# A change to a kernel

A Trainium2 kernel in Tile for eight cores. Each change is traced through the code before it is run; then its result is given, and at the end why.

## The inputs

From the reference program:

~~~python
D_MODEL = 1024
BATCH = 1
SEQ = 1024
DEPTH = 1
N_META = 16
D_MIX = D_MODEL
N_HEADS = 8
QK_NOPE = 64
QK_ROPE = 32
QK_HEAD = QK_NOPE + QK_ROPE
V_HEAD = 64
D_ATTN = N_HEADS * V_HEAD
Q_LORA = 384
KV_LORA = 256
D_RNN = D_MIX - D_ATTN
RNN_BLOCKS = 8
RNN_BW = D_RNN // RNN_BLOCKS
CONV_W = 4
CONV_PAD = (2, 1)
LRU_C = 8.0
ROPE_THETA = 10000.0
Q_BLOCK = 128
OFF_CQ = Q_LORA
OFF_CKV = OFF_CQ + KV_LORA
OFF_KR = OFF_CKV + QK_ROPE
OFF_XR = OFF_KR + D_RNN
IN_COLS = OFF_XR + D_RNN
D_FF = int(math.ceil(8 * D_MODEL / 3 / 256) * 256)
EPS = 1e-6
kernel_name = "hymba_mla_rglru_hybrid_encoder"
_drawn_inputs = setup_float32
def setup_float32(seed: int = 0) -> dict:
    key = jax.random.key(0)
    ks = iter(jax.random.split(key, 40))
    L = DEPTH
    f32 = jnp.float32
    def nrm(shape, fan_in):
        return jax.random.normal(next(ks), shape, f32) * (fan_in ** -0.5)
    def gain(shape):
        return 1.0 + 0.02 * jax.random.normal(next(ks), shape, f32)
    def bias(shape):
        return 0.01 * jax.random.normal(next(ks), shape, f32)
    x = jax.random.normal(next(ks), (BATCH, SEQ, D_MODEL), f32)
    meta_tokens = jax.random.normal(next(ks), (N_META, D_MODEL), f32)
    u = jax.random.uniform(next(ks), (L, 2, D_RNN), f32, 0.9, 0.999)
    s = u ** (1.0 / LRU_C)
    lru_lambda = jnp.log(s) - jnp.log1p(-s)
    return {
        "x": x,
        "meta_tokens": meta_tokens,
        "ln1_g": gain((L, D_MODEL)),
        "w_in": nrm((L, D_MODEL, IN_COLS), D_MODEL),
        "q_a_norm_g": gain((L, Q_LORA)),
        "w_uq": nrm((L, Q_LORA, N_HEADS * QK_HEAD), Q_LORA),
        "kv_a_norm_g": gain((L, KV_LORA)),
        "w_ukv": nrm((L, KV_LORA, N_HEADS * (QK_NOPE + V_HEAD)), KV_LORA),
        "q_norm_g": gain((L, QK_HEAD)),
        "k_norm_g": gain((L, QK_HEAD)),
        "conv_w": nrm((L, CONV_W, D_RNN), CONV_W),
        "conv_b": bias((L, D_RNN)),
        "lru_wa": nrm((L, 2, RNN_BLOCKS, RNN_BW, RNN_BW), RNN_BW),
        "lru_ba": bias((L, 2, D_RNN)),
        "lru_wi": nrm((L, 2, RNN_BLOCKS, RNN_BW, RNN_BW), RNN_BW),
        "lru_bi": bias((L, 2, D_RNN)),
        "lru_lambda": lru_lambda,
        "attn_out_g": gain((L, D_ATTN)),
        "rnn_out_g": gain((L, D_RNN)),
        "w_out": nrm((L, D_MIX, D_MODEL), D_MIX),
        "ln2_g": gain((L, D_MODEL)),
        "w_gate": nrm((L, D_MODEL, D_FF), D_MODEL),
        "w_up": nrm((L, D_MODEL, D_FF), D_MODEL),
        "w_down": nrm((L, D_FF, D_MODEL), D_FF),
    }
def setup_float32(seed=0):
    import zlib
    import numpy as np
    out = dict(_drawn_inputs(seed))
    spreads = {}
    factors = {'ln1_g': 2.73,
     'q_a_norm_g': 4.87,
     'kv_a_norm_g': 3.191,
     'q_norm_g': 4.743,
     'k_norm_g': 4.92,
     'lru_ba': 32.994,
     'lru_bi': 29.932,
     'attn_out_g': 60.043,
     'rnn_out_g': 64.973,
     'ln2_g': 14.891}
    for name, (base, spread) in spreads.items():
        noise = np.random.default_rng([zlib.crc32(name.encode()), seed]).standard_normal(out[name].shape)
        drawn = base * np.exp(spread * noise) if base else spread * noise
        out[name] = __import__('jax').numpy.asarray(drawn.astype(out[name].dtype))
    for name, factor in factors.items():
        out[name] = (out[name] * factor).astype(out[name].dtype)
    return out
def setup_inputs():
    return {k: jnp.asarray(v).astype(jnp.bfloat16) for k, v in setup_float32(0).items()}
~~~

## The kernel

This version passes the check below. Parts that the changes do not touch are left out, as marked.

~~~python
import numpy as np
import concourse.bass as bass
from concourse import mybir
BF = mybir.dt.bfloat16
F32 = mybir.dt.float32
F32R = mybir.dt.float32r
A = mybir.ActivationFunctionType
O = mybir.AluOpType
AX = mybir.AxisListType
E = mybir.EngineType
EPS = 1e-6
GROUPS = [list(range(8))]
NM = 16
T = 1040
W8 = ("core_a", "core_b", "hbm")
def input_shard_spec():
    return {
        "x": (None, W8, None),
        "conv_w": (None, None, W8),
        "conv_b": (None, W8),
        "lru_wa": (None, None, W8, None, None),
        "lru_wi": (None, None, W8, None, None),
        "lru_ba": (None, None, W8),
        "lru_bi": (None, None, W8),
        "lru_lambda": (None, None, W8),
    }
def rope_table():
    half = 16
    freqs = (1.0 / (np.float32(10000.0) ** (np.arange(half, dtype=np.float32) / np.float32(half)))).astype(np.float32)
    ang = (np.arange(T, dtype=np.float32)[:, None] * freqs[None, :]).astype(np.float32).astype(np.float64)
    c, s = np.cos(ang), np.sin(ang)
    return np.concatenate([c, c, -s, s], axis=1).astype(np.float32)
def kernel(tc, ins, outs):
# ... lines 34 to 36 left out
    rope_d = nc.inline_tensor(rope_table(), name="rope_tab")
    def link(ins_, *deps, sync=True):
        c = mybir.DependencyClass.Sync if sync else mybir.DependencyClass.NoSync
        for d in deps:
            tc.add_manual_dep(ins_.ins, d.ins.name, mybir.DependencyInfo(c, mybir.DependencyReason.DATA),
                              reason="order")
    def coll(dst, src, rearrange=None, repeat=None, stream=None):
        with tc.collective(replica_groups=GROUPS, shared_outs=[dst], sems=1, stream=stream) as cc:
            (recv,) = cc.sems
            inc = cc.remote_dma_broadcast_einops(dst, src, remote_sem=recv, rearrange=rearrange, repeat=repeat)
            cc.wait_inc(recv, inc, acquire=[dst])
    def bc(ap, n):
        return ap.unsqueeze(len(ap.shape)).to_broadcast(list(ap.shape) + [n])
    def rowb(ap, n):
        return ap.unsqueeze(1).to_broadcast([ap.shape[0], n, ap.shape[1]])
    DEPTH = 3
    streamed = []
    def stream_load(dst, src, *deps):
        d = sp.dma_start(out=dst, in_=src)
        if len(streamed) >= DEPTH:
            link(d, streamed[-DEPTH])
        link(d, *deps)
        streamed.append(d)
        return d
# ... lines 61 to 64 left out
    w_in = ins["w_in"][0].rearrange("(k p) n -> p k n", p=128)
# ... lines 66 to 68 left out
    class Space:
        def __init__(self, a, b):
            self.a, self.b = a, b
        def tile(self, shape, dt, name, bufs=1, tag=None):
            size = int(np.prod(shape[1:])) * mybir.dt.size(dt)
            size = -(-size // 32) * 32 * bufs
            busy = sorted((o, o + n) for (o, n, a, b) in placed if a <= self.b and self.a <= b)
            off = 0
            for (lo_, hi_) in busy:
                if lo_ - off >= size:
                    break
                off = max(off, hi_)
            if tag is None or tag not in tags:
                placed.append((off, size, self.a, self.b))
                if tag is not None:
                    tags[tag] = off
            else:
                off = tags[tag]
            return sb.tile(shape, dt, name=name, bufs=bufs, offset=off, **({"tag": tag} if tag else {}))
    tags = {}
    kp, p1, pa, px, pf = Space(1, 3), Space(1, 1), Space(1, 2), Space(2, 2), Space(3, 3)
# ... lines 90 to 94 left out
    ):
        def bank(b, n=1, dt=F32):
            c = n * (512 if dt == F32 else 1024)
            return pp.tile([128, c], dt, name=f"bank{b}", bufs=1, offset=2048 * b)
        wff = [kp.tile([128, 2, 8, 256], BF, name=f"wff{i}") for i in range(7)]
        wo = kp.tile([128, 8, 1024], BF, name="wo")
        xt = kp.tile([128, 1024], BF, name="xt")
        identb = kp.tile([128, 128], BF, name="identb")
        cst1 = kp.tile([128, 8], F32, name="cst1")
        cst = kp.tile([128, 12], F32, name="cst")
        cst2 = kp.tile([128, 16], F32, name="cst2")
        cstq = kp.tile([96, 2], F32, name="cstq")
        gate = kp.tile([128, 512], BF, name="gate")
        gw = kp.tile([128, 512], F32, name="gw")
        gu = kp.tile([128, 512], F32, name="gu")
        st = kp.tile([128, 80], F32, name="st")
        s3 = kp.tile([128, 16], F32, name="s3")
        mhalf = kp.tile([128, 8], F32, name="mhalf")
        ones_f = kp.tile([128, 128], F32, name="ones_f")
        identf = kp.tile([128, 128], F32, name="identf")
        wrm = kp.tile([128, 512], BF, name="wrm")
        rcvy = kp.tile([128, 8, 64], BF, name="rcvy")
        rcva = kp.tile([128, 8, 64], BF, name="rcva")
        sndy = kp.tile([128, 8, 64], BF, name="sndy")
        snda = kp.tile([128, 8, 64], BF, name="snda")
        QA, KVA, BA, BI, CW, CB = 0, 3, 5, 6, 7, 11
        MIXG, LN2 = 0, 8
        rcvk = pa.tile([128, 8, 129], F32, name="rcvk")
        rcvq = pa.tile([128, 8, 96], F32, name="rcvq")
        km = pa.tile([16, 96], F32, name="km")
        vm = pa.tile([16, 65], BF, name="vm")
        qT = pa.tile([97, 1024], F32R, name="qT")
        kT = pa.tile([97, T], F32R, name="kT")
        negm = pa.tile([128, 8], F32, name="negm")
        rn = pa.tile([128, 8], F32, name="rn")
        aa = pa.tile([128, T], F32, name="aa")
        ti = pa.tile([128, T], F32, name="ti")
        tr = pa.tile([128, T], F32, name="tr")
        th = pa.tile([128, T], F32, name="th")
        hh = pa.tile([128, T], BF, name="hh")
        hr = pa.tile([128, 1024], BF, name="hr")
        selr = pa.tile([128, 2, 64], BF, name="selr")
        rcvx = p1.tile([128, 8, 64], BF, name="rcvx")
        XR = p1.tile([128, 1044], BF, name="XR")
        WA = p1.tile([128, 128], BF, name="WA")
        WI = p1.tile([128, 128], BF, name="WI")
        dcv = p1.tile([128, 5, 128], BF, name="dcv")
        xc = p1.tile([128, T], BF, name="xc")
        sndk = p1.tile([128, 8, 129], F32, name="sndk")
        sndq = p1.tile([128, 8, 96], F32, name="sndq")
        sndx = p1.tile([128, 8, 64], BF, name="sndx")
        mt = p1.tile([16, 1024], BF, name="mt")
        wc = p1.tile([128, 8, 672], BF, name="wc")
        wx = p1.tile([128, 8, 512], BF, name="wx")
        wgt = p1.tile([128, 8, 512], BF, name="wgt")
        wuq = p1.tile([128, 3, 768], BF, name="wuq")
        wukv = p1.tile([128, 2, 1024], BF, name="wukv")
        wukvo = p1.tile([128, 2, 128], BF, name="wukvo")
        wxo = p1.tile([128, 8, 128], BF, name="wxo")
        stg1 = p1.tile([8, 128], BF, name="stg1")
        stg = p1.tile([12, 128], BF, name="stg")
        stg2 = p1.tile([16, 128], BF, name="stg2")
        stgq = p1.tile([2, 96], BF, name="stgq")
        lamc = p1.tile([128, 1], BF, name="lamc")
        wab = p1.tile([128, 2, 64], BF, name="wab")
        rt = p1.tile([128, 64], F32, name="rt")
        rtm = p1.tile([16, 64], F32, name="rtm")
        gqk = p1.tile([128, 2, 32], F32, name="gqk")
        cw5 = p1.tile([128, 5], F32, name="cw5")
        onesb = p1.tile([128, 1], BF, name="onesb")
        junk = p1.tile([128, 1024], BF, name="junk")
        hi = p1.tile([128, 8, 128], BF, name="hi")
        lo = p1.tile([128, 8, 128], BF, name="lo")
        him = p1.tile([128, 8, 16], BF, name="him")
        sqc = p1.tile([128, 5, 128], BF, name="sqc")
        chi = p1.tile([128, 5, 128], BF, name="chi")
        clo = p1.tile([128, 5, 128], BF, name="clo")
        chm = p1.tile([128, 2, 16], BF, name="chm")
        sqm = p1.tile([128, 2, 16], BF, name="sqm")
        qcs = p1.tile([128, 64], F32, name="qcs")
        kcs = p1.tile([128, 64], F32, name="kcs")
        kcm = p1.tile([16, 64], F32, name="kcm")
        kmr = p1.tile([16, 64], F32, name="kmr")
        sm_ = p1.tile([16, 16], F32, name="sm_")
        krs = p1.tile([128, 32], F32, name="krs")
        krb = p1.tile([128, 32], F32, name="krb")
        sk = p1.tile([128, 8, 64], F32, name="sk")
        sq = p1.tile([128, 8, 96], F32, name="sq")
        rB = p1.tile([128, 8, 32], F32, name="rB")
        qrs = p1.tile([128, 8, 32], F32, name="qrs")
# ... lines 185 to 191 left out
        pid = sp.partition_id()
# ... lines 193 to 205 left out
        for i in range(2):
            sp.dma_start(out=wc[:, 4 * i:4 * i + 4, 0:384], in_=w_in[:, 4 * i:4 * i + 4, 0:384])
        sp.dma_start(out=rt[:], in_=rope_d[bass.ds(pid * 128 + NM, 128), :])
        sp.dma_start(out=rtm[:], in_=rope_d[0:16, :])
        sp.dma_start(out=wuq[:], in_=w_uq)
        sp.dma_start(out=wab[:, 0, :], in_=ins["lru_wa"][0, :, 0].rearrange("d i j -> (d i) j"))
        sp.dma_start(out=wab[:, 1, :], in_=ins["lru_wi"][0, :, 0].rearrange("d i j -> (d i) j"))
        stream_load(wxo[:, :, 0:64], w_in[:, :, bass.ds(pid * 64 + 672, 64)])
        stream_load(wukvo[:], w_ukv[:, :, bass.ds(pid * 128, 128)])
        sp.dma_start(out=stg2[0:4, :], in_=row("attn_out_g").rearrange("(r f) -> r f", f=128))
        sp.dma_start(out=stg2[4:8, :], in_=row("rnn_out_g").rearrange("(r f) -> r f", f=128))
        sp.dma_start(out=stg2[8:16, :], in_=row("ln2_g").rearrange("(r f) -> r f", f=128))
        for i in range(4):
            stream_load(wgt[:, 2 * i:2 * i + 2, :], w_in[:, 2 * i:2 * i + 2, 1184:1696])
        for k in range(8):
            stream_load(wo[:, (k + 4) % 8, :], wo_d[:, (k + 4) % 8, :])
        def load_ff(tile_, ci):
            for g, src in enumerate((wg_d, wu_d)):
                for h in range(2):
                    stream_load(tile_[:, g, 4 * h:4 * h + 4, :], src[:, 4 * h:4 * h + 4, 256 * ci:256 * ci + 256])
        for ci in range(7):
# ... lines 227 to 244 left out
        for d in range(2):
            s = slice(64 * d, 64 * d + 64)
            pool.tensor_copy(selr[s, d, :], identb[s, s])
        def warm(n, cols=512, b=3):
            ps = bank(b)
            for _ in range(n):
                pe.matmul(ps[:, 0:cols], wrm[:, 0:128], wrm[:, 0:cols], start=True, stop=True)
# ... lines 252 to 260 left out
        e1, rx = st[:, 0:1], st[:, 2:3]
# ... lines 262 to 278 left out
        dve.tensor_copy(cst[:], cps[:, 0:12])
        def c_tile(j, col, g, b):
            ps = bank(b)[:, 0:128]
            i = 0
            for src in (hi, lo):
                for k in range(8):
                    pe.matmul(ps, wc[:, k, col:col + 128], src[:, k, :], start=i == 0, stop=i == 15)
                    i += 1
            act.activation(chi[:, j, :], ps, A.Copy, scale=cst[:, g:g + 1])
            dve.scalar_tensor_tensor(clo[:, j, :], ps, cst[:, g:g + 1], chi[:, j, :], O.mult, O.subtract)
            act.activation(sqc[:, j, :], ps, A.Square)
        c_tile(3, 384, KVA, 4)
        c_tile(4, 512, KVA + 1, 5)
        pool.tensor_scalar(rn[:, 1:2], rn[:, 0:1], 4.0, None, O.mult)
        pool.tensor_scalar(rn[:, 2:3], rn[:, 0:1], -4.0, None, O.mult)
        pool.tensor_scalar(rn[:, 3:5], cst[:, BA:BA + 2], 0.5, None, O.mult)
        dve.tensor_copy(cw5[0:64, 0:4], cst[0:64, CW:CW + 4])
        dve.tensor_copy(cw5[64:128, 1:5], cst[64:128, CW:CW + 4][:, ::-1])
        sm = bank(7)
        i = 0
        for src in (hi, lo):
            for k in range(8):
                pe.matmul(sm[:, 0:32], src[:, k, :], wc[:, k, 640:672], start=i == 0, stop=i == 15)
                i += 1
        act.activation(junk[0:16, :], mt[:], A.Square, accum_out=st[0:16, 1:2])
# ... lines 304 to 313 left out
        kvv = kvp[:].rearrange("p (h d) -> p h d", h=8)
        def rope_tab(dst, src, gi, n):
            pool.tensor_tensor(dst[:, 0:32], src[:, 0:32], gqk[0:n, gi, :], O.mult)
            pool.tensor_tensor(dst[:, 32:48], src[:, 32:48], gqk[0:n, gi, 16:32], O.mult)
            pool.tensor_tensor(dst[:, 48:64], src[:, 48:64], gqk[0:n, gi, 0:16], O.mult)
        te, ix, Ek, rk = st[:, 4:5], st[:, 5:6], st[:, 6:7], st[:, 7:8]
# ... lines 320 to 327 left out
        dve.tensor_scalar(uk, kss, ix, 1.0 / 96, O.mult, O.mult)
        dve.tensor_scalar(uk, uk, EPS, Ek, O.add, O.mult)
        gps_ = bank(6)
        for i in range(2):
            pe.matmul(gps_[:, 32 * i:32 * i + 32], identb[0:2, i:i + 1].to_broadcast([2, 128]), stgq[:, 64:96],
                      start=True, stop=True)
        dve.tensor_copy(gqk[:], gps_[:, 0:64].rearrange("p (i f) -> p i f", i=2))
        ssn, sn = st[:, 16:24], st[:, 24:32]
        for b in range(2):
            hs = slice(4 * b, 4 * b + 4)
            act.activation(sk[:, hs, :], kvv[:, hs, 0:64], A.Square)
            dve.tensor_reduce(ssn[:, hs], sk[:, hs, :], AX.X, O.add)
        dve.tensor_scalar(ssn, ssn, 1.0 / 96, uk, O.mult, O.add)
        pool.tensor_copy(wxo[:, :, 64:128], wxo[:, :, 0:64])
        rope_tab(kcs, rt, 1, 128)
        pool.tensor_tensor(sn, ssn, mhalf[:], O.pow)
        dve.tensor_scalar(mt[:], mt[:], st[0:16, 3:4], None, O.mult)
        c_tile(0, 0, QA, 4)
        c_tile(1, 128, QA + 1, 5)
        mps = bank(1, 1, BF)[:, 0:128].rearrange("p (k t) -> p k t", k=8)
        for k in range(8):
            pe.transpose(mps[:, k, :], mt[:, 128 * k:128 * k + 128], identb[0:16, 0:16])
        dve.tensor_tensor(him[:], mps[:], bc(cst1[:, 0:8], 16), O.mult)
        xtp = bank(0, 1, BF)
        for b in range(8):
            pe.transpose(xtp[0:64, 128 * b:128 * b + 128], rcvx[:, b, :], identb[:])
        c_tile(2, 256, QA + 2, 4)
        act.copy(XR[64:128, 2:1026], xtp[0:64, :][:, ::-1])
        dve.tensor_scalar(gk, Ek, rk, rx, O.mult, O.mult)
        dve.tensor_tensor(krb[:, 0:16], sm[:, 16:32], kcs[:, 32:48], O.mult)
        dve.tensor_tensor(krb[:, 16:32], sm[:, 0:16], kcs[:, 48:64], O.mult)
        dve.tensor_tensor(krs[:], sm[:, 0:32], kcs[:, 0:32], O.mult)
        dve.tensor_tensor(krs[:], krs[:], krb[:], O.add)
        dve.tensor_scalar(krs[:], krs[:], gk, None, O.mult)
        dve.tensor_tensor(sndk[:, :, 0:64], kvv[:, :, 0:64], bc(sn, 64), O.mult)
        pool.tensor_tensor(sndk[:, :, 64:96], rowb(krs[:], 8), bc(sn, 32), O.mult)
        act.activation(sndk[:].bitcast(BF)[:, :, 192:256], kvv[:, :, 64:128], A.Copy, scale=rk)
        xm = bank(1)
        for k in range(8):
            pe.matmul(xm[:, 0:16], wxo[:, k, :], him[:, k, :], start=k == 0, stop=k == 7)
        qps = []
        for h, b in enumerate((5, 6)):
            qp = bank(b)[:, 0:384]
# ... lines 371 to 375 left out
            if h == 0:
                for j in range(3):
                    pe.matmul(sm[:, 64:65], sqc[:, j, :], onesb[:], start=j == 0, stop=j == 2)
            qps.append(qp.rearrange("p (h d) -> p h d", h=4))
        coll(rcvk[:], sndk[:], rearrange="R p S f -> S p R f")
        rope_tab(qcs, rt, 0, 128)
        dve.tensor_copy(XR[0:64, 18:1042], xtp[0:64, :])
        for o in range(5):
            dve.tensor_scalar(dcv[:, o, :], identb[:], cw5[:, o:o + 1], None, O.mult)
        dve.tensor_copy(XR[0:64, 2:18], xm[0:64, 0:16])
        dve.tensor_copy(XR[64:128, 1026:1042], xm[64:128, 0:16][:, ::-1])
        chunks = [(0, 348), (348, 348), (696, 344)]
        def conv(ci):
            c0, n = chunks[ci]
            cp = bank(4 if ci == 1 else 0)
            for o in range(5):
                pe.matmul(cp[:, 0:n], dcv[:, o, :], XR[:, c0 + o:c0 + o + n], start=o == 0, stop=o == 4)
            dve.tensor_scalar(xc[:, c0:c0 + n], cp[:, 0:n], cst[:, CB:CB + 1], None, O.add)
        def gates(ci):
            c0, n = chunks[ci]
            s = slice(c0, c0 + n)
            rp, ip = bank(1), bank(3)
            pe.matmul(rp[:, 0:n], WA[:], xc[:, s], start=True, stop=True)
            pe.matmul(ip[:, 0:n], WI[:], xc[:, s], start=True, stop=True)
            act.activation(tr[:, s], rp[:, 0:n], A.Tanh, scale=0.5, bias=rn[:, 3:4])
            act.activation(ti[:, s], ip[:, 0:n], A.Tanh, scale=0.5, bias=rn[:, 4:5])
            act.activation(aa[:, s], tr[:, s], A.Exp, scale=rn[:, 2:3], bias=rn[:, 2:3])
            act.activation(th[:, s], tr[:, s], A.Tanh, scale=rn[:, 1:2], bias=rn[:, 1:2])
        def gates2(ci):
            c0, n = chunks[ci]
            s = slice(c0, c0 + n)
            dve.scalar_tensor_tensor(ti[:, s], ti[:, s], 1.0, xc[:, s], O.add, O.mult)
            dve.scalar_tensor_tensor(th[:, s], tr[:, s], 1.0, th[:, s], O.add, O.mult)
        def asq(ci):
            c0, n = chunks[ci]
            s = slice(c0, c0 + n)
            pool.tensor_tensor(tr[:, s], aa[:, s], aa[:, s], O.mult)
        def k_half(h):
            kt_ps = bank(2)
            for r in range(4):
                pe.transpose(kt_ps[0:96, 128 * r:128 * r + 128], rcvk[:, 4 * h + r, 0:96], identf[:])
            dve.tensor_scalar(kT[0:96, 512 * h:512 * h + 512], kt_ps[0:96, :], cstq[:, 1:2], None, O.mult)
        bq = st[:, 11:12]
        ssq, rq = st[:, 32:40], st[:, 40:48]
        def q_sums(b):
            hs = slice(4 * b, 4 * b + 4)
            qv = qps[b]
            act.activation(sq[:, hs, :], qv, A.Square)
            dve.tensor_tensor(rB[:, hs, 0:16], qv[:, :, 80:96], rowb(qcs[:, 32:48], 4), O.mult)
            dve.tensor_tensor(rB[:, hs, 16:32], qv[:, :, 64:80], rowb(qcs[:, 48:64], 4), O.mult)
            dve.tensor_tensor(qrs[:, hs, :], qv[:, :, 64:96], rowb(qcs[:, 0:32], 4), O.mult)
            dve.tensor_reduce(ssq[:, hs], sq[:, hs, :], AX.X, O.add)
            dve.tensor_scalar(ssq[:, hs], ssq[:, hs], 1.0 / 96, bq, O.mult, O.add)
            pool.tensor_tensor(rq[:, hs], ssq[:, hs], mhalf[:, 0:4], O.pow)
            dve.tensor_tensor(qrs[:, hs, :], qrs[:, hs, :], rB[:, hs, :], O.add)
        def q_out(b):
            hs = slice(4 * b, 4 * b + 4)
            dve.tensor_tensor(sndq[:, hs, 0:64], qps[b][:, :, 0:64], bc(rq[:, hs], 64), O.mult)
            if b == 0:
                dve.tensor_tensor(sndq[:, hs, 64:96], qrs[:, hs, :], bc(rq[:, hs], 32), O.mult)
            else:
                pool.tensor_tensor(sndq[:, hs, 64:96], qrs[:, hs, :], bc(rq[:, hs], 32), O.mult)
        dve.tensor_scalar(bq, sm[:, 64:65], 1.0 / 384, te, O.mult, O.add)
        dve.tensor_scalar(bq, bq, EPS, None, O.mult)
        for d in range(2):
            s = slice(64 * d, 64 * d + 64)
            pool.tensor_copy(WA[s, s], wab[s, 0, :])
            pool.tensor_copy(WI[s, s], wab[s, 1, :])
        q_sums(0)
        conv(0)
        gates(0)
        conv(1)
        q_sums(1)
        q_out(0)
        gates(1)
        conv(2)
        q_out(1)
        coll(rcvq[:], sndq[:], rearrange="R p S f -> S p R f")
        cqs = bank(4, 1, BF)
        pe.transpose(cqs[0:96, 0:2], stgq[:], identb[0:2, 0:2])
        dve.tensor_copy(cstq[:], cqs[0:96, 0:2])
        dve.memset(cstq[64:96, :], 1.0)
        for j in range(2):
            for k in range(8):
                pe.matmul(sm[:, 128 + 16 * j:144 + 16 * j], wc[:, k, 384 + 128 * j:512 + 128 * j], him[:, k, :],
                          start=k == 0, stop=k == 7)
        for k in range(8):
            pe.matmul(sm[0:16, 192:224], him[:, k, :], wc[:, k, 640:672], start=k == 0, stop=k == 7)
        cm = sm[:, 128:160].rearrange("p (j t) -> p j t", j=2)
        dve.tensor_tensor(chm[:], cm, bc(cst[:, KVA:KVA + 2], 16), O.mult)
        act.activation(sqm[:], cm, A.Square)
        asq(0)
        pool.tensor_copy(kT[96:97, 0:1024], ones_f[0:1, 0:1].to_broadcast([1, 1024]))
        pool.tensor_copy(kT[96:97, 1024:T], ones_f[0:1, 0:16])
        k_half(0)
        for j in range(2):
            pe.matmul(sm[0:16, 224:225], sqm[:, j, :], onesb[:], start=j == 0, stop=j == 1)
        for j in range(2):
            pe.matmul(sm[0:16, 320:448], chm[:, j, :], wukvo[:, j, :], start=j == 0, stop=j == 1)
        gates(2)
        mE = sm_[:, 0:1]
        mk = sm[0:16, 320:448]
        mr = sm[0:16, 192:224]
        act.activation(junk[0:16, 32:64], mr, A.Square, accum_out=sm_[:, 2:3])
        act.activation(junk[0:16, 64:128], mk[:, 0:64], A.Square, accum_out=sm_[:, 3:4])
        rope_tab(kcm, rtm, 1, 16)
        asq(1)
        dve.tensor_scalar(mE, sm[0:16, 224:225], 1.0 / 256, EPS, O.mult, O.add)
        k_half(1)
        gates2(0)
        dve.tensor_scalar(sm_[:, 2:3], sm_[:, 2:3], 1.0 / 96, EPS, O.mult, O.add)
        dve.tensor_tensor(sm_[:, 2:3], sm_[:, 2:3], mE, O.mult)
        dve.tensor_scalar(sm_[:, 1:2], sm_[:, 3:4], 1.0 / 96, sm_[:, 2:3], O.mult, O.add)
        pool.tensor_tensor(sm_[:, 4:6], sm_[:, 0:2], mhalf[0:16, 0:2], O.pow)
        dve.tensor_tensor(kmr[:, 0:32], mr, kcm[:, 0:32], O.mult)
        dve.tensor_tensor(kmr[:, 32:48], sm[0:16, 208:224], kcm[:, 32:48], O.mult)
        dve.tensor_tensor(kmr[:, 48:64], sm[0:16, 192:208], kcm[:, 48:64], O.mult)
        dve.tensor_tensor(kmr[:, 0:32], kmr[:, 0:32], kmr[:, 32:64], O.add)
        gp = bank(0)
        for k in range(8):
            pe.matmul(gp[:], hi[:, k, :], wgt[:, k, :], start=k == 0, stop=k == 7)
        asq(2)
        gates2(1)
        dve.tensor_scalar(sm_[:, 6:7], sm_[:, 0:1], sm_[:, 4:5], sm_[:, 5:6], O.mult, O.mult)
        dve.tensor_scalar(km[:, 0:64], mk[:, 0:64], sm_[:, 5:6], None, O.mult)
        dve.tensor_scalar(km[:, 64:96], kmr[:, 0:32], sm_[:, 6:7], None, O.mult)
        dve.tensor_scalar(vm[:, 0:64], mk[:, 64:128], sm_[:, 4:5], None, O.mult)
        pe.transpose(sm[0:96, 448:464], km[:], identf[0:16, 0:16])
        dve.tensor_scalar(kT[0:96, 1024:T], sm[0:96, 448:464], cstq[:, 1:2], None, O.mult)
        dve.tensor_scalar(gu[:], gp[:], rx, None, O.mult)
        gates2(2)
        vv = rcvk[:].bitcast(BF)[:, :, 192:257]
        qt = {}
        def q_transpose(c):
            if c < 2:
                qt[c] = bank(5 + c)
            p_ = qt[c % 2][0:96, 256 * (c // 2):256 * (c // 2) + 256]
            for i in range(2):
                pe.transpose(p_[:, 128 * i:128 * i + 128], rcvq[:, 2 * c + i, 0:96], identf[:])
            (dve.tensor_scalar(qT[0:96, 256 * c:256 * c + 256], p_, cstq[:, 0:1], None, O.mult) if c < 2 else
             act.activation(qT[0:96, 256 * c:256 * c + 256], p_, A.Copy, scale=cstq[:, 0:1]))
        aux = {}
        def scores(j, b):
            s_ = bank(b, 2)
            for h in range(2):
                pe.matmul(s_[:, 512 * h:512 * h + 512], qT[0:96, 128 * j:128 * j + 128],
                          kT[0:96, 512 * h:512 * h + 512], start=True, stop=True)
            dve.tensor_reduce(negm[:, j:j + 1], s_[:], AX.X, O.max, negate=True)
        def meta_scores(c):
            aux[c] = bank(5)
            for i in range(2):
                j = 2 * c + i
                pe.matmul(aux[c][:, 256 + 16 * i:272 + 16 * i], qT[0:96, 128 * j:128 * j + 128], kT[0:96, 1024:T],
                          start=True, stop=True)
        def max_row(c):
            nm2 = pa.tile([128, 2], F32, name="nm2", tag="nm2", bufs=2)
            dve.tensor_reduce(nm2[:], aux[c][:, 256:288].rearrange("p (j m) -> p j m", j=2), AX.X, O.max, negate=True)
            dve.tensor_tensor(nm2[:], negm[:, 2 * c:2 * c + 2], nm2[:], O.min)
            for i in range(2):
                pe.transpose(aux[c][0:1, 128 * i:128 * i + 128], nm2[:, i:i + 1], identf[:])
            act.copy(qT[96:97, 256 * c:256 * c + 256], aux[c][0:1, 0:256])
        P = {}
        def expo(c, t):
            if t == 0:
                P[c] = pa.tile([128, 9, 256], BF, name="P", tag="P", bufs=2)
            qs = slice(256 * c, 256 * c + 256)
            s_ps = bank(4 if (t // 2 + c) % 2 else 6)
            m = 2 if t < 8 else 1
            n = 128 if t < 8 else 16
            for i in range(m):
                pe.matmul(s_ps[0:n, 256 * i:256 * i + 256], kT[:, 128 * (t + i):128 * (t + i) + n], qT[:, qs],
                          start=True, stop=True)
            act.activation(P[c][0:n, t:t + m, :], s_ps[0:n, 0:256 * m].rearrange("p (i q) -> p i q", i=m), A.Exp,
                           scale=96.0 ** -0.5)
        def pv(c):
            op = bank(7)
            for i in range(2):
                for t in range(9):
                    n = 128 if t < 8 else 16
                    pe.matmul(op[:, 65 * i:65 * i + 65], P[c][0:n, t, 128 * i:128 * i + 128],
                              vv[:, t, :] if t < 8 else vm[:], start=t == 0, stop=t == 8)
            ov = op[:, 0:130].rearrange("p (j d) -> p j d", j=2)
            rc = pa.tile([128, 2], F32, name="rc", tag="rc", bufs=2)
            dve.reciprocal(rc[:], ov[:, :, 64])
            dve.tensor_tensor(snda[:, 2 * c:2 * c + 2, :], ov[:, :, 0:64], bc(rc[:], 64), O.mult)
        q_transpose(0)
        q_transpose(1)
        act.activation(tr[:], th[:], A.Sqrt, scale=0.25)
        scores(0, 2)
        q_transpose(2)
        scores(1, 0)
        q_transpose(3)
        meta_scores(0)
        for c in range(4):
            max_row(c)
            if c < 3:
                scores(2 * c + 2, 2)
            expo(c, 0)
            expo(c, 2)
            if c < 3:
                scores(2 * c + 3, 0)
                meta_scores(c + 1)
            if c:
                pv(c - 1)
            if c < 3:
                c0, n = chunks[c]
                s = slice(c0, c0 + n)
                pool.tensor_tensor(ti[:, s], ti[:, s], tr[:, s], O.mult)
                dve.tensor_tensor_scan(hh[:, s], aa[:, s], ti[:, s], 0.0 if c == 0 else hh[:, c0 - 1:c0], O.mult, O.add)
            expo(c, 4)
            expo(c, 6)
            expo(c, 8)
            if c == 0:
                pool.tensor_tensor(gw[:], gu[:], gu[:], O.mult)
                pool.tensor_scalar(gw[:], gw[:], 0.044715, 1.0, O.mult, O.add)
                pool.tensor_tensor(gw[:], gw[:], gu[:], O.mult)
            if c == 1:
                act.activation(gw[:], gw[:], A.Tanh, scale=0.7978845608028654)
            if c == 2:
                pool.tensor_copy(hr[64:128, :], hh[64:128, 0:1024][:, ::-1])
                pool.tensor_scalar(gw[:], gw[:], 0.5, 0.5, O.mult, O.add)
                pool.tensor_tensor(gate[:], gw[:], gu[:], O.mult)
        yp = bank(0)
        for b in range(8):
            pe.matmul(yp[:, 64 * b:64 * b + 64], hh[:, 16 + 128 * b:144 + 128 * b], selr[:, 0, :], start=True, stop=False)
            pe.matmul(yp[:, 64 * b:64 * b + 64], hr[:, 128 * b:128 * b + 128], selr[:, 1, :], start=False, stop=True)
        dve.tensor_copy(sndy[:], yp[:].rearrange("p (b c) -> p b c", b=8))
        coll(rcvy[:], sndy[:], rearrange="R p S f -> S p R f")
        pv(3)
        coll(rcva[:], snda[:], rearrange="R p S f -> S p R f")
        cps2 = bank(4, 1, BF)
        pe.transpose(cps2[:, 0:16], stg2[:], identb[0:16, 0:16])
        dve.tensor_copy(cst2[:], cps2[:, 0:16])
        wffb = [pw.tile([128, 2, 8, 256], BF, name=f"wffb{i}") for i in range(4)]
        wd = [pw.tile([128, 22, 256], BF, name=f"wd{i}") for i in range(2)]
        for ci in range(7, 11):
            load_ff(wffb[ci - 7], ci)
        wff += wffb
        def load_wd(tile_, g):
            for (a, b) in ((0, 6), (6, 12), (12, 18), (18, 22)):
                stream_load(tile_[:, a:b, :], wd_d[:, a:b, 256 * g:256 * g + 256])
        for g in range(2):
            load_wd(wd[g], g)
        wd2 = [pf.tile([128, 22, 256], BF, name=f"wd{i}") for i in (2, 3)]
# ... lines 620 to 622 left out
        yb = pf.tile([128, 512], BF, name="yb")
        jk = pf.tile([128, 1024], BF, name="jk")
        xR = pf.tile([128, 1024], F32, name="xR")
        mT = pf.tile([128, 8, 128], BF, name="mT")
        hb = pf.tile([128, 1024], BF, name="hb")
        hT = pf.tile([128, 8, 128], BF, name="hT")
        h2 = pf.tile([128, 1024], F32, name="h2")
        rbm = pf.tile([128, 128], F32, name="rbm")
        rb = pf.tile([128, 128], F32, name="rb")
        actT = pf.tile([128, 22, 128], BF, name="actT")
        fin = pf.tile([128, 4, 256], BF, name="fin")
        gat = [pf.tile([128, 8, 256], BF, name=f"gat{i}") for i in range(4)]
        av = rcva[:].rearrange("p s c -> p (s c)")
        dve.tensor_tensor(yb[:], rcvy[:].rearrange("p s c -> p (s c)"), gate[:], O.mult)
        def mixed(src, col, k0, bt, bp):
            tp = bank(bt, 1, BF)[:, 0:512].rearrange("p (s t) -> p s t", s=4)
            for k in range(4):
# ... lines 640 to 676 left out
        for ci in range(11):
# ... lines 678 to 690 left out
            t1 = pf.tile([128, 2, 128], F32, name="t1", tag="t1", bufs=2)
            t2 = pf.tile([128, 2, 128], F32, name="t2", tag="t2", bufs=2)
# ... lines 693 to 696 left out
        ov = out[0].rearrange("(r p) n -> p r n", p=128)
# ... lines 698 to 709 left out
~~~

## The check

Each version is built for the chip and then run in the instruction-level simulator with its race detector on. The run must end, and the outputs must be finite and agree with the reference within bounds. A version can fail by a data race, a semaphore race, a deadlock, NaN or inf, wrong values, a read of memory that it has not written, or a refusal by the build. The simulator fills memory that was never written with NaN and refuses most reads of bytes that still belong to an earlier tile. Tile gives a tile its slot at its first write; tiles of one tag take their slots in the order in which the code first writes them, while other ready work may be reordered; a deadlock over slots is found when the kernel is built.

## Change 1, to the kernel above

~~~diff
--- before.py
+++ after.py
@@ -210,7 +210,8 @@
         sp.dma_start(out=wuq[:], in_=w_uq)
         sp.dma_start(out=wab[:, 0, :], in_=ins["lru_wa"][0, :, 0].rearrange("d i j -> (d i) j"))
         sp.dma_start(out=wab[:, 1, :], in_=ins["lru_wi"][0, :, 0].rearrange("d i j -> (d i) j"))
-        stream_load(wxo[:, :, 0:64], w_in[:, :, bass.ds(pid * 64 + 672, 64)])
+        for h in range(2):
+            stream_load(wxo[:, :, 64 * h:64 * h + 64], w_in[:, :, bass.ds(pid * 64 + 672, 64)])
         stream_load(wukvo[:], w_ukv[:, :, bass.ds(pid * 128, 128)])
         sp.dma_start(out=stg2[0:4, :], in_=row("attn_out_g").rearrange("(r f) -> r f", f=128))
         sp.dma_start(out=stg2[4:8, :], in_=row("rnn_out_g").rearrange("(r f) -> r f", f=128))
@@ -294,6 +295,8 @@
         pool.tensor_scalar(rn[:, 3:5], cst[:, BA:BA + 2], 0.5, None, O.mult)
         dve.tensor_copy(cw5[0:64, 0:4], cst[0:64, CW:CW + 4])
         dve.tensor_copy(cw5[64:128, 1:5], cst[64:128, CW:CW + 4][:, ::-1])
+        for o in range(5):
+            dve.tensor_scalar(dcv[:, o, :], identb[:], cw5[:, o:o + 1], None, O.mult)
         sm = bank(7)
         i = 0
         for src in (hi, lo):
@@ -332,14 +335,14 @@
             pe.matmul(gps_[:, 32 * i:32 * i + 32], identb[0:2, i:i + 1].to_broadcast([2, 128]), stgq[:, 64:96],
                       start=True, stop=True)
         dve.tensor_copy(gqk[:], gps_[:, 0:64].rearrange("p (i f) -> p i f", i=2))
+        rope_tab(kcs, rt, 1, 128)
         ssn, sn = st[:, 16:24], st[:, 24:32]
         for b in range(2):
             hs = slice(4 * b, 4 * b + 4)
             act.activation(sk[:, hs, :], kvv[:, hs, 0:64], A.Square)
             dve.tensor_reduce(ssn[:, hs], sk[:, hs, :], AX.X, O.add)
+        act.activation(sndk[:].bitcast(BF)[:, :, 192:256], kvv[:, :, 64:128], A.Copy, scale=rk)
         dve.tensor_scalar(ssn, ssn, 1.0 / 96, uk, O.mult, O.add)
-        pool.tensor_copy(wxo[:, :, 64:128], wxo[:, :, 0:64])
-        rope_tab(kcs, rt, 1, 128)
         pool.tensor_tensor(sn, ssn, mhalf[:], O.pow)
         dve.tensor_scalar(mt[:], mt[:], st[0:16, 3:4], None, O.mult)
         c_tile(0, 0, QA, 4)
@@ -351,20 +354,23 @@
         xtp = bank(0, 1, BF)
         for b in range(8):
             pe.transpose(xtp[0:64, 128 * b:128 * b + 128], rcvx[:, b, :], identb[:])
-        c_tile(2, 256, QA + 2, 4)
         act.copy(XR[64:128, 2:1026], xtp[0:64, :][:, ::-1])
+        dve.tensor_copy(XR[0:64, 18:1042], xtp[0:64, :])
         dve.tensor_scalar(gk, Ek, rk, rx, O.mult, O.mult)
         dve.tensor_tensor(krb[:, 0:16], sm[:, 16:32], kcs[:, 32:48], O.mult)
         dve.tensor_tensor(krb[:, 16:32], sm[:, 0:16], kcs[:, 48:64], O.mult)
         dve.tensor_tensor(krs[:], sm[:, 0:32], kcs[:, 0:32], O.mult)
         dve.tensor_tensor(krs[:], krs[:], krb[:], O.add)
         dve.tensor_scalar(krs[:], krs[:], gk, None, O.mult)
+        c_tile(2, 256, QA + 2, 4)
         dve.tensor_tensor(sndk[:, :, 0:64], kvv[:, :, 0:64], bc(sn, 64), O.mult)
         pool.tensor_tensor(sndk[:, :, 64:96], rowb(krs[:], 8), bc(sn, 32), O.mult)
-        act.activation(sndk[:].bitcast(BF)[:, :, 192:256], kvv[:, :, 64:128], A.Copy, scale=rk)
-        xm = bank(1)
-        for k in range(8):
-            pe.matmul(xm[:, 0:16], wxo[:, k, :], him[:, k, :], start=k == 0, stop=k == 7)
+        coll(rcvk[:], sndk[:], rearrange="R p S f -> S p R f")
+        rope_tab(qcs, rt, 0, 128)
+        for d in range(2):
+            s = slice(64 * d, 64 * d + 64)
+            pool.tensor_copy(WA[s, s], wab[s, 0, :])
+            pool.tensor_copy(WI[s, s], wab[s, 1, :])
         qps = []
         for h, b in enumerate((5, 6)):
             qp = bank(b)[:, 0:384]
@@ -377,13 +383,18 @@
                 for j in range(3):
                     pe.matmul(sm[:, 64:65], sqc[:, j, :], onesb[:], start=j == 0, stop=j == 2)
             qps.append(qp.rearrange("p (h d) -> p h d", h=4))
-        coll(rcvk[:], sndk[:], rearrange="R p S f -> S p R f")
-        rope_tab(qcs, rt, 0, 128)
-        dve.tensor_copy(XR[0:64, 18:1042], xtp[0:64, :])
-        for o in range(5):
-            dve.tensor_scalar(dcv[:, o, :], identb[:], cw5[:, o:o + 1], None, O.mult)
-        dve.tensor_copy(XR[0:64, 2:18], xm[0:64, 0:16])
-        dve.tensor_copy(XR[64:128, 1026:1042], xm[64:128, 0:16][:, ::-1])
+        xm = bank(1)
+        for k in range(8):
+            pe.matmul(xm[:, 0:16], wxo[:, k, :], him[:, k, :], start=k == 0, stop=k == 7)
+        cqs = bank(4, 1, BF)
+        pe.transpose(cqs[0:96, 0:2], stgq[:], identb[0:2, 0:2])
+        for j in range(2):
+            for k in range(8):
+                pe.matmul(sm[:, 128 + 16 * j:144 + 16 * j], wc[:, k, 384 + 128 * j:512 + 128 * j], him[:, k, :],
+                          start=k == 0, stop=k == 7)
+        for k in range(8):
+            pe.matmul(sm[0:16, 192:224], him[:, k, :], wc[:, k, 640:672], start=k == 0, stop=k == 7)
+        cm = sm[:, 128:160].rearrange("p (j t) -> p j t", j=2)
         chunks = [(0, 348), (348, 348), (696, 344)]
         def conv(ci):
             c0, n = chunks[ci]
@@ -437,73 +448,56 @@
                 pool.tensor_tensor(sndq[:, hs, 64:96], qrs[:, hs, :], bc(rq[:, hs], 32), O.mult)
         dve.tensor_scalar(bq, sm[:, 64:65], 1.0 / 384, te, O.mult, O.add)
         dve.tensor_scalar(bq, bq, EPS, None, O.mult)
-        for d in range(2):
-            s = slice(64 * d, 64 * d + 64)
-            pool.tensor_copy(WA[s, s], wab[s, 0, :])
-            pool.tensor_copy(WI[s, s], wab[s, 1, :])
         q_sums(0)
+        q_sums(1)
+        dve.tensor_copy(XR[0:64, 2:18], xm[0:64, 0:16])
+        dve.tensor_copy(XR[64:128, 1026:1042], xm[64:128, 0:16][:, ::-1])
         conv(0)
-        gates(0)
-        conv(1)
-        q_sums(1)
-        q_out(0)
-        gates(1)
-        conv(2)
-        q_out(1)
-        coll(rcvq[:], sndq[:], rearrange="R p S f -> S p R f")
-        cqs = bank(4, 1, BF)
-        pe.transpose(cqs[0:96, 0:2], stgq[:], identb[0:2, 0:2])
-        dve.tensor_copy(cstq[:], cqs[0:96, 0:2])
-        dve.memset(cstq[64:96, :], 1.0)
-        for j in range(2):
-            for k in range(8):
-                pe.matmul(sm[:, 128 + 16 * j:144 + 16 * j], wc[:, k, 384 + 128 * j:512 + 128 * j], him[:, k, :],
-                          start=k == 0, stop=k == 7)
-        for k in range(8):
-            pe.matmul(sm[0:16, 192:224], him[:, k, :], wc[:, k, 640:672], start=k == 0, stop=k == 7)
-        cm = sm[:, 128:160].rearrange("p (j t) -> p j t", j=2)
         dve.tensor_tensor(chm[:], cm, bc(cst[:, KVA:KVA + 2], 16), O.mult)
         act.activation(sqm[:], cm, A.Square)
-        asq(0)
-        pool.tensor_copy(kT[96:97, 0:1024], ones_f[0:1, 0:1].to_broadcast([1, 1024]))
-        pool.tensor_copy(kT[96:97, 1024:T], ones_f[0:1, 0:16])
-        k_half(0)
+        gates(0)
+        q_out(0)
+        conv(1)
         for j in range(2):
             pe.matmul(sm[0:16, 224:225], sqm[:, j, :], onesb[:], start=j == 0, stop=j == 1)
         for j in range(2):
             pe.matmul(sm[0:16, 320:448], chm[:, j, :], wukvo[:, j, :], start=j == 0, stop=j == 1)
-        gates(2)
+        q_out(1)
+        coll(rcvq[:], sndq[:], rearrange="R p S f -> S p R f")
         mE = sm_[:, 0:1]
         mk = sm[0:16, 320:448]
         mr = sm[0:16, 192:224]
         act.activation(junk[0:16, 32:64], mr, A.Square, accum_out=sm_[:, 2:3])
         act.activation(junk[0:16, 64:128], mk[:, 0:64], A.Square, accum_out=sm_[:, 3:4])
-        rope_tab(kcm, rtm, 1, 16)
-        asq(1)
+        gates(1)
+        conv(2)
+        dve.tensor_copy(cstq[:], cqs[0:96, 0:2])
+        dve.memset(cstq[64:96, :], 1.0)
         dve.tensor_scalar(mE, sm[0:16, 224:225], 1.0 / 256, EPS, O.mult, O.add)
-        k_half(1)
-        gates2(0)
         dve.tensor_scalar(sm_[:, 2:3], sm_[:, 2:3], 1.0 / 96, EPS, O.mult, O.add)
         dve.tensor_tensor(sm_[:, 2:3], sm_[:, 2:3], mE, O.mult)
         dve.tensor_scalar(sm_[:, 1:2], sm_[:, 3:4], 1.0 / 96, sm_[:, 2:3], O.mult, O.add)
         pool.tensor_tensor(sm_[:, 4:6], sm_[:, 0:2], mhalf[0:16, 0:2], O.pow)
+        asq(0)
+        rope_tab(kcm, rtm, 1, 16)
+        k_half(0)
         dve.tensor_tensor(kmr[:, 0:32], mr, kcm[:, 0:32], O.mult)
         dve.tensor_tensor(kmr[:, 32:48], sm[0:16, 208:224], kcm[:, 32:48], O.mult)
         dve.tensor_tensor(kmr[:, 48:64], sm[0:16, 192:208], kcm[:, 48:64], O.mult)
+        gates2(0)
         dve.tensor_tensor(kmr[:, 0:32], kmr[:, 0:32], kmr[:, 32:64], O.add)
-        gp = bank(0)
-        for k in range(8):
-            pe.matmul(gp[:], hi[:, k, :], wgt[:, k, :], start=k == 0, stop=k == 7)
-        asq(2)
-        gates2(1)
         dve.tensor_scalar(sm_[:, 6:7], sm_[:, 0:1], sm_[:, 4:5], sm_[:, 5:6], O.mult, O.mult)
+        gates(2)
+        asq(1)
+        pool.tensor_copy(kT[96:97, 0:1024], ones_f[0:1, 0:1].to_broadcast([1, 1024]))
+        pool.tensor_copy(kT[96:97, 1024:T], ones_f[0:1, 0:16])
+        k_half(1)
         dve.tensor_scalar(km[:, 0:64], mk[:, 0:64], sm_[:, 5:6], None, O.mult)
         dve.tensor_scalar(km[:, 64:96], kmr[:, 0:32], sm_[:, 6:7], None, O.mult)
         dve.tensor_scalar(vm[:, 0:64], mk[:, 64:128], sm_[:, 4:5], None, O.mult)
-        pe.transpose(sm[0:96, 448:464], km[:], identf[0:16, 0:16])
-        dve.tensor_scalar(kT[0:96, 1024:T], sm[0:96, 448:464], cstq[:, 1:2], None, O.mult)
-        dve.tensor_scalar(gu[:], gp[:], rx, None, O.mult)
-        gates2(2)
+        gp = bank(4)
+        for k in range(8):
+            pe.matmul(gp[:], hi[:, k, :], wgt[:, k, :], start=k == 0, stop=k == 7)
         vv = rcvk[:].bitcast(BF)[:, :, 192:257]
         qt = {}
         def q_transpose(c):
@@ -515,12 +509,19 @@
             (dve.tensor_scalar(qT[0:96, 256 * c:256 * c + 256], p_, cstq[:, 0:1], None, O.mult) if c < 2 else
              act.activation(qT[0:96, 256 * c:256 * c + 256], p_, A.Copy, scale=cstq[:, 0:1]))
         aux = {}
-        def scores(j, b):
-            s_ = bank(b, 2)
+        S = {}
+        def scores_mm(j):
+            S[j] = bank(2 - 2 * (j % 2), 2)
             for h in range(2):
-                pe.matmul(s_[:, 512 * h:512 * h + 512], qT[0:96, 128 * j:128 * j + 128],
+                pe.matmul(S[j][:, 512 * h:512 * h + 512], qT[0:96, 128 * j:128 * j + 128],
                           kT[0:96, 512 * h:512 * h + 512], start=True, stop=True)
-            dve.tensor_reduce(negm[:, j:j + 1], s_[:], AX.X, O.max, negate=True)
+        def scores_max(j):
+            dve.tensor_reduce(negm[:, j:j + 1], S[j][:], AX.X, O.max, negate=True)
+        nm2 = {}
+        def meta_max(c):
+            nm2[c] = pa.tile([128, 2], F32, name="nm2", tag="nm2", bufs=2)
+            dve.tensor_reduce(nm2[c][:], aux[c][:, 256:288].rearrange("p (j m) -> p j m", j=2), AX.X, O.max,
+                              negate=True)
         def meta_scores(c):
             aux[c] = bank(5)
             for i in range(2):
@@ -528,11 +529,9 @@
                 pe.matmul(aux[c][:, 256 + 16 * i:272 + 16 * i], qT[0:96, 128 * j:128 * j + 128], kT[0:96, 1024:T],
                           start=True, stop=True)
         def max_row(c):
-            nm2 = pa.tile([128, 2], F32, name="nm2", tag="nm2", bufs=2)
-            dve.tensor_reduce(nm2[:], aux[c][:, 256:288].rearrange("p (j m) -> p j m", j=2), AX.X, O.max, negate=True)
-            dve.tensor_tensor(nm2[:], negm[:, 2 * c:2 * c + 2], nm2[:], O.min)
+            dve.tensor_tensor(nm2[c][:], negm[:, 2 * c:2 * c + 2], nm2[c][:], O.min)
             for i in range(2):
-                pe.transpose(aux[c][0:1, 128 * i:128 * i + 128], nm2[:, i:i + 1], identf[:])
+                pe.transpose(aux[c][0:1, 128 * i:128 * i + 128], nm2[c][:, i:i + 1], identf[:])
             act.copy(qT[96:97, 256 * c:256 * c + 256], aux[c][0:1, 0:256])
         P = {}
         def expo(c, t):
@@ -547,44 +546,62 @@
                           start=True, stop=True)
             act.activation(P[c][0:n, t:t + m, :], s_ps[0:n, 0:256 * m].rearrange("p (i q) -> p i q", i=m), A.Exp,
                            scale=96.0 ** -0.5)
-        def pv(c):
-            op = bank(7)
+        op = {}
+        def pv_mm(c):
+            op[c] = bank(7)
             for i in range(2):
                 for t in range(9):
                     n = 128 if t < 8 else 16
-                    pe.matmul(op[:, 65 * i:65 * i + 65], P[c][0:n, t, 128 * i:128 * i + 128],
+                    pe.matmul(op[c][:, 65 * i:65 * i + 65], P[c][0:n, t, 128 * i:128 * i + 128],
                               vv[:, t, :] if t < 8 else vm[:], start=t == 0, stop=t == 8)
-            ov = op[:, 0:130].rearrange("p (j d) -> p j d", j=2)
+        def pv_norm(c):
+            ov = op[c][:, 0:130].rearrange("p (j d) -> p j d", j=2)
             rc = pa.tile([128, 2], F32, name="rc", tag="rc", bufs=2)
             dve.reciprocal(rc[:], ov[:, :, 64])
             dve.tensor_tensor(snda[:, 2 * c:2 * c + 2, :], ov[:, :, 0:64], bc(rc[:], 64), O.mult)
+        def scan(ci):
+            c0, n = chunks[ci]
+            s = slice(c0, c0 + n)
+            pool.tensor_tensor(ti[:, s], ti[:, s], tr[:, s], O.mult)
+            dve.tensor_tensor_scan(hh[:, s], aa[:, s], ti[:, s], 0.0 if ci == 0 else hh[:, c0 - 1:c0], O.mult, O.add)
         q_transpose(0)
         q_transpose(1)
+        asq(2)
+        gates2(1)
+        scores_mm(0)
+        pe.transpose(sm[0:96, 448:464], km[:], identf[0:16, 0:16])
+        dve.tensor_scalar(kT[0:96, 1024:T], sm[0:96, 448:464], cstq[:, 1:2], None, O.mult)
+        scores_max(0)
+        q_transpose(2)
+        scores_mm(1)
+        q_transpose(3)
+        gates2(2)
         act.activation(tr[:], th[:], A.Sqrt, scale=0.25)
-        scores(0, 2)
-        q_transpose(2)
-        scores(1, 0)
-        q_transpose(3)
+        dve.tensor_scalar(gu[:], gp[:], rx, None, O.mult)
         meta_scores(0)
+        meta_max(0)
+        scores_max(1)
         for c in range(4):
+            if c < 3:
+                scores_mm(2 * c + 2)
             max_row(c)
             if c < 3:
-                scores(2 * c + 2, 2)
+                scores_max(2 * c + 2)
             expo(c, 0)
             expo(c, 2)
             if c < 3:
-                scores(2 * c + 3, 0)
+                scores_mm(2 * c + 3)
                 meta_scores(c + 1)
+                meta_max(c + 1)
+                scores_max(2 * c + 3)
+            expo(c, 4)
             if c:
-                pv(c - 1)
-            if c < 3:
-                c0, n = chunks[c]
-                s = slice(c0, c0 + n)
-                pool.tensor_tensor(ti[:, s], ti[:, s], tr[:, s], O.mult)
-                dve.tensor_tensor_scan(hh[:, s], aa[:, s], ti[:, s], 0.0 if c == 0 else hh[:, c0 - 1:c0], O.mult, O.add)
-            expo(c, 4)
+                pv_mm(c - 1)
+                pv_norm(c - 1)
             expo(c, 6)
             expo(c, 8)
+            if c < 3:
+                scan(c)
             if c == 0:
                 pool.tensor_tensor(gw[:], gu[:], gu[:], O.mult)
                 pool.tensor_scalar(gw[:], gw[:], 0.044715, 1.0, O.mult, O.add)
@@ -601,7 +618,8 @@
             pe.matmul(yp[:, 64 * b:64 * b + 64], hr[:, 128 * b:128 * b + 128], selr[:, 1, :], start=False, stop=True)
         dve.tensor_copy(sndy[:], yp[:].rearrange("p (b c) -> p b c", b=8))
         coll(rcvy[:], sndy[:], rearrange="R p S f -> S p R f")
-        pv(3)
+        pv_mm(3)
+        pv_norm(3)
         coll(rcva[:], snda[:], rearrange="R p S f -> S p R f")
         cps2 = bank(4, 1, BF)
         pe.transpose(cps2[:, 0:16], stg2[:], identb[0:16, 0:16])
~~~

### Trace

1. Hunks in order.
 - Loads: `wxo[:, :, 64:128]` comes from a second DMA instead of a Pool copy.
 - `dcv` scaling moves up behind `cw5`.
 - `rope_tab(kcs...)` and the ACT write of `sndk` move up.
 - The `XR[0:64, 18:1042]` copy moves up and `c_tile(2)` (bank 4) moves down.
 - `coll(rcvk)`, `qcs`, `WA` and `WI` move before the q projection; `xm` (bank 1), `cqs` (bank 4) and the meta products in `sm` (bank 7) move to behind it.
 - The conv/gates/q section is reordered; `gp` goes from bank 0 to bank 4, and `gu` moves down.
 - `scores`, `max_row` and `pv` split into matmul and vector parts with dicts `S`, `nm2`, `op`; a `scan` function is added.
 - The pre-loop, the loop and the tail are reordered accordingly.

2. `wxo`. For h = 0 and 1 the destinations are `64 * h:64 * h + 64`, both halves, from the same source columns at `pid * 64 + 672`. `xm` reads `wxo[:, k, :]`, 128 columns, all written. From the fourth on, each load gets a `link` to the third load before it, always an earlier instruction, so the chain has no cycle. Closed.

3. Early `dcv`. It reads `identb` and `cw5`. The printed copies write rows 0–63 columns 0–3 and rows 64–127 columns 1–4. Who writes the two leftover quarter columns is in left-out lines (left out). No printed line between the new and old positions writes `cw5`.

4. Early `kcs` and `sndk`. `rope_tab(kcs, rt, 1, 128)` now follows `dve.tensor_copy(gqk[:], ...)`, its producer. The ACT write uses `scale=rk`; its producer is in left-out lines, and no printed line between the new place and the old one writes `st[:, 7:8]`. It writes bf16 columns 192–255, which are fp32 columns 96–127; the other printed writers take 0–63 and 64–95. All three precede `coll(rcvk[:], sndk[:], ...)` in the code. Disjoint and ordered.

5. `XR` and bank 0. ACT and VectorE both read `xtp` in bank 0. The Trainium skill (PSUM) says two engines on one bank and quadrant collide, reads included; Tile serializes same-bank pairs of different engines within one tensor, and both readers use the one tile `xtp`. `conv(0)` takes bank 0 only after both copies. Closed.

6. Bank 4, the suspicious one. Code order of first writes: `c_tile(3)`, `c_tile(0)`, `c_tile(2)`, `cqs`, `conv(1)`'s `cp`, `gp`, `expo`. The transpose fills `cqs`, but `dve.tensor_copy(cstq[:], cqs[0:96, 0:2])` now stands after `conv(1)` and `conv(2)`. Does `conv(1)` overwrite `cqs`, or wait for ever? Its first matmul needs `cqs` released, and the release depends on every accessor, the late copy included. So it cannot overwrite early. For a cycle, the copy would have to depend on `conv(1)`. It reads only `cqs` and writes `cstq`, whose first writer it is. It becomes ready once the transpose is complete, and ready work may be scheduled ahead of blocked work. VectorE can therefore take the copy while `conv(1)` is blocked on its slot. No cycle follows from the printed lines; a scheduler that kept strict code order on VectorE, with the `xc` write in front, would lock. The stated reordering rule speaks against that.

7. Rest of bank 4. `cp` is read inside `conv(1)`. `gp` is written after that, and read by `dve.tensor_scalar(gu[:], gp[:], ...)` before the loop. The first `expo` in bank 4 is c = 0, t = 2, since (1 + 0) % 2 = 1. That is after `gu`.

8. Bank 1. `mps` is read into `him`, then `xm` is written, then both `XR` edge copies read it before `gates(0)` takes bank 1 for `rp`. `conv(0)` needs columns 2–17, and its copy precedes it. Closed by order.

9. Bank 7. Do the groups in `sm` open at once? Each printed group runs start to stop before the next: columns 0–31, column 64, columns 128–143, 144–159, 192–223, 224, 320–447, then the transpose at 448–463. The skill's PSUM page says `first_mm` clears bits, not data, so finished columns survive. Two TensorE instructions in one tile keep queue order. All reads of `sm`, ending with the `kT` copy of 448–463, precede `pv_mm(0)` in the code, the first `op` on bank 7.

10. Meta values. `cm` is written before `chm` and `sqm`; `chm` feeds 320–447, `sqm` feeds 224; `mE`, `km` and `vm` follow in order. `km` is finished before its transpose, and `kT[0:96, 1024:T]` before `meta_scores(0)`. `cstq` is written before `k_half(0)`. Row 96 of `kT` is written before any `expo`.

11. The `tr` recurrence. `asq` replaces `tr` by a², which `gates2` then reads. Pairs: `asq(0)` before `gates2(0)`; `asq(1)` before `gates2(1)`; `asq(2)` before `gates2(2)`. Is any chunk consumed before squaring? No. The Sqrt over all 1040 columns of `th` follows `gates2(2)`, and the scans follow the Sqrt. Values are kept.

12. q path. `q_sums(1)` still precedes `q_out(0)`. `ssq`, `rq`, `qrs` and `rB` use separate head slices per half, and `qps` stays in banks 5 and 6. `q_transpose(0)` and `(1)` take those banks after `q_out`. GpSimd operands in `q_out(1)` are SBUF, as they must be.

13. Scores. `scores_mm(0)` takes banks 2 and 3 after `k_half(1)` and `gates(2)`; `scores_mm(1)` takes banks 0 and 1 after `conv(2)` and `gates(2)`.
 - c = 0: `scores_mm(2)` takes banks 2–3 after `scores_max(0)`; `scores_mm(3)` takes 0–1 after `scores_max(1)`.
 - c = 1 uses 4 and 5, with maxima 2 and 3 already taken.
 - c = 3 issues none; `max_row(3)` reads `negm[:, 6:8]`, both written at c = 2.
 - Inputs: `qT` to column 1023 after `q_transpose(3)`.

14. `aux` and `nm2`. `meta_scores(0)` takes bank 5 after `q_transpose(2)`'s use of it. `meta_scores(c + 1)` follows `max_row(c)`, which ends with the copy out of `aux[c]`. `nm2` has two slots: `nm2[2]` needs `nm2[0]`, last read in `max_row(0)`. Free by then.

15. `P` and `op`. `P[2]` reuses `P[0]`'s slot; `pv_mm(0)` is issued at c = 1, before. `op[c]` is normalised immediately after its matmuls, so bank 7 never holds two live tiles. The tail calls `pv_mm(3)` and `pv_norm(3)` before `coll(rcva...)`.

16. `scan(c)` at c = 1 reads `hh[:, 347:348]`, written at c = 0. At c = 2 the reversed `hr` copy comes after `scan(2)`. `yp` takes bank 0 after `scores_max(7)`, issued at c = 2.

17. Weighing: steps 2 to 16 leave no certain fault. The riskiest new access is the late read of `cqs` after `conv(1)` asks for bank 4. It is closed by `dve.tensor_copy(cstq[:], cqs[0:96, 0:2])` depending on nothing but the transpose, so the slot can be freed. A slot deadlock is the leading alternative. The forecast is that the version passes.

Verdict before the run: it passes the check (chance of passing: 77 in 100).

### Result

The version deadlocked.

~~~text
concourse.bass_interp.DeadlockException: Deadlock detected!
Tile bank4_640 (needed by I-641, InstMatmult from kernel.py::403) is waiting for a slot of tag 'offset=8192 bytes=2048 bufs=1 align_bytes=32' of pool 'ps' (bufs=1); all of that tag's slots are held by bank4_575.
Tile wffb0_1028 (needed by I-1034, InstDMACopy from kernel.py::55) is waiting for a slot of tag 'offset=124992 bytes=8192 bufs=1 align_bytes=32' of pool 'sb' (bufs=1); live tiles on the bytes of that tag's free slots: WA_146, WI_147, XR_145, dcv_148, xc_149.
If the tiles on a line above must be live at the same time, raise bufs= for their tag or give some of them another tag.
If tiles on the same bytes must be live at the same time, give one of them other bytes, for example with offset= or a larger ring window.
Core 0, ins I-642, InstMatmult from kernel.py::403 deadlocked waiting for instruction I-641, InstMatmult from kernel.py::403 to start in instruction I-642
Core 0, ins I-643, InstMatmult from kernel.py::403 deadlocked waiting for instruction I-642, InstMatmult from kernel.py::403 to start in instruction I-643
Core 0, ins I-646, InstTensorScalarPtr from kernel.py::404 deadlocked waiting for instruction I-645, InstMatmult from kernel.py::403 to complete in instruction I-646
Core 0, ins I-647, InstMatmult from kernel.py::462 deadlocked waiting for instruction I-645, InstMatmult from kernel.py::403 to start in instruction I-647
Core 0, ins I-648, InstMatmult from kernel.py::462 deadlocked waiting for instruction I-647, InstMatmult from kernel.py::462 to start in instruction I-648
Core 0, ins I-649, InstMatmult from kernel.py::464 deadlocked waiting for instruction I-648, InstMatmult from kernel.py::462 to start in instruction I-649
Core 0, ins I-650, InstMatmult from kernel.py::464 deadlocked waiting for instruction I-648, InstMatmult from kernel.py::462 to start in instruction I-650
[cut]
~~~

## Trying a fix

bank4_640, needed by I-641 at line 403, is the `cp` of `conv(1)`; its slot is held by bank4_575, which is `cqs`. The change put `pe.transpose(cqs...)` ahead of `conv(1)` but left its only reader, `dve.tensor_copy(cstq[:], cqs[0:96, 0:2])`, behind `conv(1)` and `conv(2)`. On VectorE the reader stands behind I-646 (line 404, the `xc` write), which waits for I-645, and I-645 follows I-641. The copy never releases `cqs`: the lock that step 6 raised and dismissed. The wffb0_1028 line follows from it: WA, WI, XR, dcv and xc still await the convolutions. The message is cut after I-650. One repair is to read `cqs` before the next bank 4 tile; directly behind the transpose keeps the early transpose. The other printed bank reuses all have their last read earlier in the code.

~~~diff
--- before.py
+++ after.py
@@ -389,4 +389,6 @@
         cqs = bank(4, 1, BF)
         pe.transpose(cqs[0:96, 0:2], stgq[:], identb[0:2, 0:2])
+        dve.tensor_copy(cstq[:], cqs[0:96, 0:2])
+        dve.memset(cstq[64:96, :], 1.0)
         for j in range(2):
             for k in range(8):
@@ -472,6 +474,4 @@
         gates(1)
         conv(2)
-        dve.tensor_copy(cstq[:], cqs[0:96, 0:2])
-        dve.memset(cstq[64:96, :], 1.0)
         dve.tensor_scalar(mE, sm[0:16, 224:225], 1.0 / 256, EPS, O.mult, O.add)
         dve.tensor_scalar(sm_[:, 2:3], sm_[:, 2:3], 1.0 / 96, EPS, O.mult, O.add)
~~~

The copy now needs only the transpose, whose bank was last used by `c_tile(2)`, read earlier in the code. It precedes I-646 on VectorE, so `cqs` is released before `conv(1)` asks for bank 4. The memset still follows the copy, both before `k_half(0)`. No tile or byte is added. The remaining risk is a fault hidden behind the lock, in left-out lines or in the reordered attention section; a recount of banks 0 to 7, `nm2` and `P` finds none. Chance of passing: 88 in 100.

The patched version passed the check.

The run confirms that reading `cqs` directly behind its transpose ends the lock; nothing was run on a chip. It cures the fault and keeps the early transpose, giving up only the late place of the copy and memset, now ahead of both `q_sums`. Directly before `conv(1)` would also do by the code, untried. The forecast's recount of "banks 0 to 7" could not cover the left-out allocation behind `kvv`.

## Why change 1 failed

The rule that decides the case is Tile's release rule: a one-slot tile keeps its slot until all its accessors are done, so its last reader must be able to run before the next owner's first write. In the first passing kernel `cqs` was first written after all three convs and read at once, so no conv could wait for its reader.

On a chip. The build stops while the instructions are being ordered, so no program exists and nothing reaches a chip.

The trace in hindsight. Step 6 went wrong: "VectorE can therefore take the copy while `conv(1)` is blocked on its slot. No cycle follows from the printed lines". It had found the right pair and even named the lock that would follow if code order held on VectorE. It then turned "other ready work may be reordered" into a promise that this copy would be moved ahead. Step 17 repeats it: the slot "can be freed" because the copy depends only on the transpose. A slip without effect on the result is in step 3: its "two leftover quarter columns" of `cw5` are half columns, rows 0–63 of column 4 and rows 64–127 of column 0.

The printed code showed the risk beforehand: two allocations of bank 4 at one offset with `bufs=1`, the first one's sole reader written after the second one's writer, and on the same engine as `conv(1)`'s own reader `dve.tensor_scalar(xc[:, c0:c0 + n], ...)`.

Steps 8 and 9 hold: they rest on readers written before the next owner of the bank, the condition that step 6 lacked. The patched version supplies it for `cqs` and passes.

To carry over. When a change hoists a PSUM tile's writer but leaves its reader behind, check that the last reader is written before the next first write of the same one-slot bank; where code order holds on the reader's engine, the reader cannot move ahead of work that waits for that bank.
